# A change to a kernel

A Trainium2 kernel in Tile. Each change is traced through the code before it is run; then its result is given, and at the end why.

## The inputs

From the reference program:

~~~python
D_MODEL = 1024
BATCH = 1
SEQ = 512
DEPTH = 2
CHUNK = 64
N_A_LAYERS = DEPTH // 2
N_B_LAYERS = DEPTH - N_A_LAYERS
A_HEADS = 8
A_KEY_DIM = 128
A_VAL_DIM = D_MODEL // A_HEADS
A_FORGET_DIM = A_HEADS * A_KEY_DIM
A_IN_DIM = 2 * A_FORGET_DIM + 2 * D_MODEL
B_HEADS = 16
B_HEAD_DIM = D_MODEL // B_HEADS
B_DIM = B_HEADS * B_HEAD_DIM
B_PAST_CHUNKS = 8
B_BAND = (B_PAST_CHUNKS + 1) * CHUNK
REL_CLIP = 256
N_REL = REL_CLIP + CHUNK
FFN_DIM = -(-8 * D_MODEL // (3 * 256)) * 256
NORM_EPS = 1e-6
N_MOD = 6
MASK_VALUE = -1e30
MIN_FORGET = 1e-30
kernel_name = "yoco_hgrn2_chunk_band_attention_trunk"
_drawn_inputs = setup_inputs
def setup_inputs(seed: int = 0) -> dict:
    key = jax.random.key(seed)
    ks = jax.random.split(key, 24)
    f32 = jnp.float32
    nrm = lambda k, shape, s: jax.random.normal(k, shape, f32) * s
    D = D_MODEL
    return {
        "x": nrm(ks[0], (BATCH, SEQ, D), 1.0),
        "c": nrm(ks[1], (BATCH, D), 1.0),
        "mod_w": nrm(ks[2], (DEPTH, D, N_MOD * D), 0.5 * D ** -0.5),
        "mod_b": nrm(ks[3], (DEPTH, N_MOD * D), 0.02),
        "norm_mix": 1.0 + nrm(ks[4], (DEPTH, D), 0.02),
        "norm_ffn": 1.0 + nrm(ks[5], (DEPTH, D), 0.02),
        "ffn_w_in": nrm(ks[6], (DEPTH, D, 2 * FFN_DIM), D ** -0.5),
        "ffn_w_out": nrm(ks[7], (DEPTH, FFN_DIM, D), FFN_DIM ** -0.5),
        "a_w_in": nrm(ks[8], (N_A_LAYERS, D, A_IN_DIM), D ** -0.5),
        "a_w_out": nrm(ks[9], (N_A_LAYERS, D, D), D ** -0.5),
        "a_lb": nrm(ks[10], (N_A_LAYERS, A_FORGET_DIM), 1.0),
        "a_out_norm": 1.0 + nrm(ks[11], (N_A_LAYERS, A_VAL_DIM), 0.02),
        "kv_norm": 1.0 + nrm(ks[12], (D,), 0.02),
        "kv_mod_w": nrm(ks[13], (D, 2 * D), 0.5 * D ** -0.5),
        "kv_mod_b": nrm(ks[14], (2 * D,), 0.02),
        "kv_w": nrm(ks[15], (D, 2 * B_DIM), D ** -0.5),
        "b_w_q": nrm(ks[16], (N_B_LAYERS, D, B_DIM), D ** -0.5),
        "b_w_o": nrm(ks[17], (N_B_LAYERS, B_DIM, D), B_DIM ** -0.5),
        "b_rel_bias": nrm(ks[18], (N_B_LAYERS, N_REL, B_HEADS), 0.5),
        "final_norm": 1.0 + nrm(ks[19], (D,), 0.02),
    }
def setup_inputs(seed=0):
    import zlib
    import numpy as np
    out = dict(_drawn_inputs(seed))
    spreads = {}
    factors = {'norm_mix': 8.0,
     'norm_ffn': 6.835,
     'a_out_norm': 8.0,
     'kv_norm': 8.0,
     'kv_mod_b': 8.0,
     'b_rel_bias': 2.705,
     'final_norm': 2.838}
    for name, (base, spread) in spreads.items():
        noise = np.random.default_rng([zlib.crc32(name.encode()), seed]).standard_normal(out[name].shape)
        drawn = base * np.exp(spread * noise) if base else spread * noise
        out[name] = __import__('jax').numpy.asarray(drawn.astype(out[name].dtype))
    for name, factor in factors.items():
        out[name] = (out[name] * factor).astype(out[name].dtype)
    return out
~~~

## The kernel

This version passes the check below. Parts that the changes do not touch are left out, as marked.

~~~python
from contextlib import ExitStack
from itertools import chain as _chain
import numpy as np
import concourse.bass as bass
import concourse.tile as tile
from concourse import mybir
from concourse._compat import with_exitstack
F32 = mybir.dt.float32
F32R = mybir.dt.float32r
U8 = mybir.dt.uint8
AF = mybir.ActivationFunctionType
ALU = mybir.AluOpType
P = 128
D = 1024
S = 512
KT = D // P
NB = S // P
FF = 2816
FT = FF // P
AH = 8
BH = 16
BD = 64
NREL = 320
EPS = 1e-6
NEG = -1e30
MIN_FORGET = 1e-30
C_C = 0
C_MB = 8
C_KVB = C_MB + 96
C_NM = C_KVB + 16
C_NF = C_NM + 16
C_KVN = C_NF + 16
C_FIN = C_KVN + 8
C_LB = C_FIN + 8
C_ON = C_LB + 8
NCOL = C_ON + 1
FAST = (1,)
PLAIN = 3
SPLIT_NOW = 4
CUT, WRITE_AT = 256, 11
FINE = (0, 1, 2, 4, 8, 16)
V1_AFTER, CREDIT, RATES = 1, 3.0, (3.5, 16, 2.0, 56, 1.5)
KEEP = 3
EARLY = (3, 5)
GATES = {1: (), 2: (0,), 3: (1, 2), 4: (3,)}
@with_exitstack
def trunk(ctx: ExitStack, tc: tile.TileContext, d, out):
    nc = tc.nc
    T, A, V, G = nc.tensor, nc.scalar, nc.vector, nc.gpsimd
    cst = ctx.enter_context(tc.tile_pool(name="cst", bufs=1))
    wp = ctx.enter_context(tc.tile_pool(name="wp", bufs=3))
    sm = ctx.enter_context(tc.tile_pool(name="sm", bufs=3))
    pp = ctx.enter_context(tc.tile_pool(name="pp", bufs=8, space=bass.MemoryType.PSUM))
    def bank(name):
        return pp.tile([P, S], F32, tag="ps", name=name)
    cols = cst.tile([P, NCOL], F32, tag="cols", name="cols")
    nc.sync.dma_start(cols, d["cols"])
    ident = cst.tile([P, P], F32, tag="ident", name="ident")
    nc.sync.dma_start(ident, d["ident"])
    h = [cst.tile([P, S], F32, tag=f"h{j}", name=f"h{j}") for j in range(KT)]
    for j in range(KT):
        nc.sync.dma_start(h[j], d["xT"][j * P:(j + 1) * P, :])
    ones = cst.tile([P, P], F32, tag="ones", name="ones")
    V.memset(ones, 1.0)
    mean_col = cst.tile([P, 1], F32, tag="mean", name="mean")
    V.memset(mean_col, 1.0 / D)
    eps = cst.tile([P, 1], F32, tag="eps", name="eps")
    V.memset(eps, EPS)
    nhalf = cst.tile([P, 8], F32, tag="nhalf", name="nhalf")
    V.memset(nhalf, -0.5)
    lb = cst.tile([P, AH], F32, tag="lb", name="lb")
    oml = cst.tile([P, AH], F32, tag="oml", name="oml")
    lbt = sm.tile([P, AH], F32, tag="lbt", name="lbt")
    V.tensor_sub(lbt, cols[:, C_LB:C_LB + AH], cols[:, C_LB:C_LB + AH])
    lbe = sm.tile([P, AH], F32, tag="lbe", name="lbe")
    A.activation(lbe, lbt, AF.Exp)
    lbr = sm.tile([P, AH], F32, tag="lbr", name="lbr")
    V.reciprocal(lbr, lbe)
    lbs = sm.tile([P, AH], F32, tag="lbs", name="lbs")
    V.tensor_mul(lbs, lbe, lbr)
    V.tensor_sub(lb, lbs, lbs)
    V.tensor_scalar(oml, lb, -1.0, 1.0, op0=ALU.mult, op1=ALU.add)
    cact = cst.tile([P, KT], F32, tag="cact", name="cact")
    csig = sm.tile([P, KT], F32, tag="csig", name="csig")
    A.activation(csig, cols[:, C_C:C_C + KT], AF.Sigmoid)
    V.tensor_mul(cact, cols[:, C_C:C_C + KT], csig)
    def split(raw, nk, n, nm, tag):
        wh = wp.tile([P, nk, n], F32R, tag=tag + "h", name=f"{nm}_h")
        wl = wp.tile([P, nk, n], F32R, tag=tag + "l", name=f"{nm}_l")
        A.activation(wh, raw, AF.Copy)
        V.tensor_sub(wl, raw, wh)
        return wh, wl
    plan = weight_plan(d)
    ready = {}
    shifts, partial = {}, {}
    state = {"loaded": 0, "split": 0, "used": 0}
    raws = {}
    LOAD_AHEAD, SPLIT_AHEAD = 2, 1
    def load(n):
        while state["loaded"] < min(n, len(plan)):
            key, src, nk, n_ = plan[state["loaded"]]
            nm = "_".join(str(x) for x in key)
            raws[key] = wp.tile([P, nk, n_], F32, tag="raw", name=f"r_{nm}")
            nc.sync.dma_start(raws[key], src)
            state["loaded"] += 1
    def fetch(i, ahead):
        load(i + LOAD_AHEAD + 1)
        while state["split"] < min(i + ahead + 1, len(plan)) and plan[state["split"]][0][-1] not in ("c1", "c2"):
            key, _, nk, n = plan[state["split"]]
            nm = "_".join(str(x) for x in key)
            raw = raws.pop(key)
            ready[key] = split(raw, nk, n, nm, "w")
            if key in shifts:
                sh = shifts[key]
                pa = sm.tile([P, P], F32, tag="wsh", name=f"wsh_{nm}", bufs=2)
                V.tensor_scalar_mul(pa, raw[:, 0, :], sh[:, 0:1])
                for kt in range(1, nk):
                    V.scalar_tensor_tensor(pa, raw[:, kt, :], sh[:, kt:kt + 1], pa, op0=ALU.mult, op1=ALU.add)
                partial[key] = pa
            state["split"] += 1
    def weight(key, ahead=SPLIT_AHEAD):
        assert plan[state["used"]][0] == key, (plan[state["used"]][0], key)
        fetch(state["used"], ahead)
        state["used"] += 1
        return ready.pop(key)
    def take(key):
        assert plan[state["used"]][0] == key, (plan[state["used"]][0], key)
        load(state["used"] + LOAD_AHEAD + 1)
        state["used"] += 1
        state["split"] = state["used"]
        return raws.pop(key)
    def mm3(ps, w, kt, u, start, stop):
        wh, wl = w
        uh, ul = u
        T.matmul(ps, wh[:, kt, :], uh, start=start, stop=False)
        T.matmul(ps, wh[:, kt, :], ul, start=False, stop=False)
        T.matmul(ps, wl[:, kt, :], uh, start=False, stop=stop)
    def proj(key, u, res, kts=range(KT)):
        w = weight(key)
        ps = bank("_".join(str(x) for x in key))
        for kt in range(KT):
            mm3(ps, w, kt, u[kt], kt == 0, kt == KT - 1)
            if kt == KT - 1:
                res.append(ps)
            yield
    def proj_tok(key, u, res):
        pss = [bank("_".join(str(x) for x in key) + f"_{b}") for b in range(NB)]
        for kp in range(KT // 2):
            wh, wl = weight(key + (kp,))
            for k2 in range(2):
                kt = 2 * kp + k2
                uh, ul = u[kt]
                for b in range(NB):
                    c = slice(b * P, (b + 1) * P)
                    T.matmul(pss[b], uh[:, c], wh[:, k2, :], start=kt == 0, stop=False)
                    T.matmul(pss[b], uh[:, c], wl[:, k2, :], start=False, stop=False)
                    T.matmul(pss[b], ul[:, c], wh[:, k2, :], start=False, stop=kt == KT - 1)
                    if kt == KT - 1 and b == NB - 1:
                        res += pss
                    yield
    def usplit(pool, tag, src, nm):
        uh = pool.tile([P, S], F32R, tag=tag + "h", name=nm + "h")
        ul = pool.tile([P, S], F32R, tag=tag + "l", name=nm + "l")
        A.activation(uh, src, AF.Copy)
        V.tensor_sub(ul, src, uh)
        return uh, ul
    def square_into(acc, j, nm, c=slice(0, S)):
        if j == 0:
            A.activation(acc[:, c], h[0][:, c], AF.Square)
            return
        sq = sm.tile([P, S], F32, tag="sq", name=f"{nm}_sq{j}_{c.start}", bufs=2)
        if j < KT - 1 or nm == "n0":
            A.activation(sq[:, c], h[j][:, c], AF.Square)
        else:
            V.tensor_mul(sq[:, c], h[j][:, c], h[j][:, c])
        V.tensor_add(acc[:, c], acc[:, c], sq[:, c])
    def mean_square(acc, nm, b0=0, b1=NB):
        pst = bank(f"{nm}_ss{b0}")
        for b in range(b0, b1):
            T.matmul(pst[:, b:b + 1], acc[:, b * P:(b + 1) * P], mean_col, start=True, stop=True)
        return pst
    def rstd(pst, nm, b0=0, b1=NB):
        n = b1 - b0
        ms = sm.tile([P, NB], F32, tag="ms", name=f"{nm}_ms{b0}")
        A.activation(ms[:, 0:n], pst[:, b0:b1], AF.Identity, bias=eps)
        rs = sm.tile([P, NB], F32, tag="rs", name=f"{nm}_rs{b0}")
        G.tensor_tensor(rs[:, 0:n], ms[:, 0:n], nhalf[:, 0:n], op=ALU.pow)
        return rs
    def bcast(rs, nm, b0=0, b1=NB):
        n = b1 - b0
        dg = sm.tile([P, NB, P], F32, tag="ut", name=f"{nm}_dg{b0}", bufs=2)
        rb = bank(f"{nm}_rb{b0}")
        for b in range(n):
            V.tensor_scalar_mul(dg[:, b, :], ident, rs[:, b:b + 1])
            T.matmul(rb[:, b * P:(b + 1) * P], ones, dg[:, b, :], start=True, stop=True)
        return rb[:, 0:n * P]
    def rstd_bcast(pst, nm, b0=0, b1=NB):
        return bcast(rstd(pst, nm, b0, b1), nm, b0, b1)
    def scaled(j, a, nm):
        uh = cst.tile([P, S], F32R, tag=f"uh{j}", name=f"{nm}h{j}", bufs=1)
        ul = cst.tile([P, S], F32R, tag=f"ul{j}", name=f"{nm}l{j}", bufs=1)
        state["scaled"] = A.activation(uh, h[j], AF.Identity, scale=a)
        V.scalar_tensor_tensor(ul, h[j], a, uh, op0=ALU.mult, op1=ALU.subtract)
        return uh, ul
    def early_pair(keys, us, acc, nm):
        ws = [weight(k) for k in keys]
        pss = [bank("e_" + "_".join(str(x) for x in k)) for k in keys]
        def go(k0, k1):
            for kt in range(k0, k1):
                for w, ps in zip(ws, pss):
                    mm3(ps, w, kt, us[kt], kt == 0, kt == KT - 1)
        go(0, EARLY[0])
        pst = mean_square(acc, nm)
        go(EARLY[0], EARLY[1])
        rb = rstd_bcast(pst, nm)
        go(EARLY[1], KT)
        pb = bank(nm + "_b")
        for i, k in enumerate(keys):
            T.matmul(pb[:, i:i + 1], partial.pop(k), ones[:, 0:1], start=True, stop=True)
        bs = sm.tile([P, 2], F32, tag="ebias", name=nm + "_bias")
        V.tensor_copy(bs, pb[:, 0:2])
        rbs = sm.tile([P, S], F32, tag="sq", name=nm + "_rbs", bufs=2)
        A.activation(rbs, rb, AF.Copy)
        outs = []
        for i, ps in enumerate(pss):
            t = sm.tile([P, S], F32, tag="et", name=f"{nm}_z{i}", bufs=2)
            V.tensor_mul(t, ps, rbs)
            outs.append((t, bs[:, i:i + 1]))
        return outs, rb
    def modulated(pool, tag, j, rb, a, sh, nm):
        t = sm.tile([P, S], F32, tag="ut", name=f"{nm}_t{j}", bufs=2)
        V.scalar_tensor_tensor(t, h[j], a, rb, op0=ALU.mult, op1=ALU.mult)
        uh = pool.tile([P, S], F32R, tag=f"{tag}h{j}", name=f"{nm}h{j}", bufs=1)
        ul = pool.tile([P, S], F32R, tag=f"{tag}l{j}", name=f"{nm}l{j}", bufs=1)
        state["modulated_act"] = A.activation(uh, t, AF.Identity, bias=sh)
        state["modulated"] = V.scalar_tensor_tensor(ul, t, sh, uh, op0=ALU.add, op1=ALU.subtract)
        return uh, ul
    def mod_vector(i, bcol, mc):
        raw = sm.tile([P, KT], F32, tag="mcol", name=f"mcol{i}", bufs=2)
        for j in range(KT):
            mw = mp.tile([P, D], F32, tag="mraw", name=f"mw{i}_{j}", bufs=2)
            nc.sync.dma_start(mw, d["modw"][i, j])
            with tc.issue_after(state["mods_after"].ins):
                V.scalar_tensor_tensor(mw, mw, 1.0, crow, op0=ALU.mult, op1=ALU.mult, accum_out=raw[:, j:j + 1])
            yield
        V.tensor_add(mc, raw, cols[:, bcol:bcol + KT])
    def drain(gen):
        for _ in gen:
            pass
    def gain_scale(gcol, sc, nm):
        a = cst.tile([P, KT], F32, tag=nm, name=nm)
        V.scalar_tensor_tensor(a, sc, 1.0, cols[:, gcol:gcol + KT], op0=ALU.add, op1=ALU.mult)
        return a
    def residual(j, ps, g, c=slice(0, S)):
        V.scalar_tensor_tensor(h[j][:, c], ps[:, c], g[:, j:j + 1], h[j][:, c], op0=ALU.mult, op1=ALU.add)
    def fast_inputs(fp, rb, a, sh, nm):
        his, los, ss = [], [], []
        for j in range(KT // 2):
            x = fp.tile([P, 4, S // 2], F32, tag=f"ab{j}", name=f"{nm}_x{j}")
            s = fp.tile([P, 4, S // 2], F32, tag=f"ab{4 + j}", name=f"{nm}_s{j}")
            hi = fp.tile([P, 8, S // 2], F32R, tag=f"uo{j}", name=f"{nm}_h{j}")
            lo = [cst.tile([P, 2, S // 2], F32R, tag=f"u{'hl'[q % 2]}{2 * j + q // 2}", name=f"{nm}_l{j}_{q}", bufs=1)
                  for q in range(4)]
            for e in range(2):
                k = 2 * j + e
                t = bank(f"{nm}_t{k}")
                q = slice(2 * e, 2 * e + 2)
                V.scalar_tensor_tensor(t, h[k], a[:, k:k + 1], rb, op0=ALU.mult, op1=ALU.mult)
                t = t.rearrange("p (a c) -> p a c", a=2)
                A.activation(hi[:, q, :], t, AF.Identity, bias=sh[:, k:k + 1])
                V.scalar_tensor_tensor(lo[e], t, sh[:, k:k + 1], hi[:, q, :], op0=ALU.add, op1=ALU.subtract)
                A.activation(x[:, q, :], t, AF.Identity, bias=sh[:, k:k + 1])
            G.tensor_tensor(s[:, 0, :], x[:, 0, :], x[:, 2, :], op=ALU.add)
            G.tensor_tensor(s[:, 2, :], x[:, 1, :], x[:, 0, :], op=ALU.subtract)
            G.tensor_tensor(s[:, 1, :], s[:, 0, :], x[:, 1, :], op=ALU.subtract)
            G.tensor_tensor(s[:, 3, :], x[:, 3, :], s[:, 1, :], op=ALU.subtract)
            his.append(hi)
            los.append(lo)
            ss.append(s)
        def sums(j):
            A.activation(his[j][:, 4:8, :], ss[j], AF.Copy)
            for q in range(2, 4):
                V.tensor_sub(los[j][q], ss[j][:, 2 * q - 4:2 * q - 2, :], his[j][:, 2 * q:2 * q + 2, :])
        return his, los, sums
    def ffn(layer, z0, u, g2, side, finish):
        nm = f"f{layer}"
        fast = layer in FAST
        with tc.tile_pool(name=nm, bufs=1) as fp:
            a = []
            raw_a = {}
            if fast:
                his, los, sums = fast_inputs(fp, *u, nm)
                def slot(j, s):
                    return his[j][:, s, :], los[j][s // 2][:, s % 2, :]
                u = [(his[k // 2][:, 2 * (k % 2):2 * (k % 2) + 2, :].rearrange("p a c -> p (a c)"),
                      los[k // 2][k % 2].rearrange("p a c -> p (a c)")) for k in range(KT)]
            def activated(n):
                if not fast or n < SPLIT_NOW:
                    return sm.tile([P, S], F32, tag="sq", name=f"{nm}_at{n}", bufs=2)
                g, e = divmod(n - SPLIT_NOW, 2)
                if e == 0:
                    raw_a[g] = fp.tile([P, 2, S], F32, tag=f"ab{g}", name=f"{nm}_ar{g}")
                return raw_a[g][:, e, :]
            def kept(n, at):
                a.append(usplit(fp, f"a{n}", at, f"{nm}_a{n}") if not fast or n < SPLIT_NOW else at)
            for n in range(PLAIN if fast else FT):
                sg = sm.tile([P, S], F32, tag="ut", name=f"{nm}_s{n}", bufs=2)
                at = activated(n)
                if n == 0:
                    (tg, bg), (tu, bu) = z0
                    A.activation(sg, tg, AF.Silu, bias=bg)
                    V.scalar_tensor_tensor(at, tu, bu, sg, op0=ALU.add, op1=ALU.mult)
                else:
                    res = []
                    drain(proj((nm, n, 0), u, res))
                    next(side, None)
                    next(side, None)
                    drain(proj((nm, n, 1), u, res))
                    next(side, None)
                    A.activation(sg, res[0], AF.Silu)
                    V.tensor_mul(at, res[1], sg)
                kept(n, at)
                if fast and n:
                    for j in range(2 * n - 2, 2 * n):
                        sums(j)
            if fast:
                fast_tiles(fp, nm, slot, activated, kept, side)
            room = [(f"uo{j}", 2) for j in range(4)] + [("x1", 1), ("x2", 1)] + [(f"ab{g}", 1) for g in range(9)]
            places = []
            def parts(k):
                if isinstance(a[k], tuple):
                    return a[k]
                if not places:
                    tag, m = room.pop(0)
                    t = fp.tile([P, 2 * m, S], F32R, tag=tag, name=f"{nm}_p{k}")
                    places.extend((t[:, 2 * i, :], t[:, 2 * i + 1, :]) for i in range(m))
                ah, al = places.pop(0)
                A.activation(ah, a[k], AF.Copy)
                V.tensor_sub(al, a[k], ah)
                a[k] = ah, al
                return a[k]
            chunks = ((0, 8), (8, 8), (16, 6))
            if fast:
                pss = [bank(f"{nm}_o{n}_0") for n in range(2)]
                for ci, (k0, nk) in enumerate(chunks):
                    ws = [weight((nm, "o", n, ci)) for n in range(2)]
                    for kt in range(nk):
                        k = k0 + kt
                        if k + 1 < FT:
                            parts(k), parts(k + 1)
                        for w, ps in zip(ws, pss):
                            mm3(ps, w, kt, a[k], k == 0, k == FT - 1)
                    next(side, None)
                    next(side, None)
                for n, ps in enumerate(pss):
                    residual(n, ps, g2)
                    later = finish(n, slice(0, S))
            for n in range(2 if fast else 0, KT):
                ws = []
                cuts = (slice(0, S),) if n < KT - 1 or not layer else (slice(0, CUT), slice(CUT, S))
                for c in cuts:
                    ps = bank(f"{nm}_o{n}_{c.start}")
                    for ci, (k0, nk) in enumerate(chunks):
                        if c.start == 0:
                            ws.append(weight((nm, "o", n, ci)))
                        for kt in range(nk):
                            k = k0 + kt
                            if c.start and k in later:
                                later.pop(k)()
                            mm3(ps[:, c], ws[ci], kt, [x[:, c] for x in a[k]], k == 0, k == FT - 1)
                        next(side, None)
                    residual(n, ps, g2, c)
                    later = finish(n, c)
            drain(side)
    def fast_tiles(fp, nm, slot, activated, kept, side):
        H = S // 2
        ops = {}
        def halves(key, raw, n_):
            wh = wp.tile([P, n_, 4, P], F32R, tag="wh", name=f"{key}_h")
            wl = wp.tile([P, n_, 4, P], F32R, tag="wl", name=f"{key}_l")
            A.activation(wh, raw, AF.Copy)
            V.tensor_sub(wl, raw, wh)
            return [(wh[:, i], wl[:, i]) for i in range(n_)]
        def prepare(n):
            m = f"{nm}_{n}"
            c1 = take((nm, n, "c1")).rearrange("p (o j) c -> p o j c", o=2)
            c2 = take((nm, n, "c2")).rearrange("p (o j) c -> p o j c", o=2)
            x1 = fp.tile([P, 2, 4, P], F32, tag="x1", name=f"{m}_x1")
            x2 = fp.tile([P, 2, 4, P], F32, tag="x2", name=f"{m}_x2")
            b11, b21, b22, b12 = c1[:, 0], c1[:, 1], c2[:, 0], c2[:, 1]
            t2, t1, t3, t4 = x1[:, 0], x1[:, 1], x2[:, 0], x2[:, 1]
            ops[n, 1], ops[n, 2] = halves(f"{m}_w1", c1, 2)
            V.tensor_sub(t1, b12, b11)
            V.tensor_sub(t2, b22, t1)
            yield
            ops[n, 6], ops[n, 5] = halves(f"{m}_w2", x1, 2)
            V.tensor_sub(t3, b22, b12)
            V.tensor_sub(t4, b21, t2)
            yield
            ops[n, 7], ops[n, 4] = halves(f"{m}_w3", x2, 2)
            yield
            ops[n, 3], = halves(f"{m}_w4", c2[:, 0:1], 1)
            yield
        def stream():
            for n in range(PLAIN, FT):
                yield from prepare(n)
        def product(n, i, ps, s, start, stop):
            wh, wl = ops.pop((n, i))
            for j in range(4):
                uh, ul = slot(j, s)
                f = start and j == 0
                T.matmul(ps, wh[:, j, :], uh, start=f, stop=False, skip_group_check=True)
                T.matmul(ps, wh[:, j, :], ul, start=False, stop=False, skip_group_check=True)
                T.matmul(ps, wl[:, j, :], uh, start=False, stop=stop and j == 3, skip_group_check=True)
        chunks = stream()
        done = {"n": 0}
        def ahead(upto):
            while done["n"] < upto and next(chunks, chunks) is not chunks:
                done["n"] += 1
        AHEAD = 2
        for i, n in enumerate(range(PLAIN, FT)):
            at = activated(n)
            r1, r2, r3 = (bank(f"{nm}_r{q}_{n}")[:, 0:H] for q in (1, 2, 3))
            pu = sm.tile([P, 2, H], F32, tag="ut", name=f"{nm}_pu{n}", bufs=2)
            qu = sm.tile([P, 2, H], F32, tag="et", name=f"{nm}_qu{n}", bufs=2)
            p1, u2, p5, u3 = pu[:, 0, :], pu[:, 1, :], qu[:, 0, :], qu[:, 1, :]
            row1, row2 = at[:, H:S], at[:, 0:H]
            ahead(4 * i + 1 + AHEAD)
            product(n, 1, r1, 1, True, True)
            A.activation(p1, r1, AF.Copy)
            product(n, 2, r3, 3, True, True)
            ahead(4 * i + 2 + AHEAD)
            V.tensor_add(p1, r3, p1)
            A.activation(p1, p1, AF.Silu)
            product(n, 6, r1, 5, False, True)
            A.activation(u2, r1, AF.Copy)
            product(n, 5, r2, 4, True, True)
            A.activation(p5, r2, AF.Copy)
            ahead(4 * i + 3 + AHEAD)
            product(n, 7, r1, 6, False, True)
            A.activation(u3, r1, AF.Copy)
            ahead(4 * i + 4 + AHEAD)
            product(n, 3, r2, 7, False, True)
            V.tensor_add(row2, u3, p5)
            V.tensor_add(row1, r2, u2)
            V.tensor_mul(row1, row1, p1)
            product(n, 4, r1, 2, False, True)
            A.activation(p5, r1, AF.Silu)
            V.tensor_mul(row2, row2, p5)
            kept(n, at)
            next(side, None)
        fetch(state["used"] - 1, 1)
    mods = ctx.enter_context(ExitStack())
    mp = mods.enter_context(tc.tile_pool(name="mods", bufs=2))
    crow = mp.tile([P, D], F32, tag="crow", name="crow", bufs=1)
    mix = ctx.enter_context(ExitStack())
    hp = mix.enter_context(tc.tile_pool(name="hgrn", bufs=1))
    up = cst
    acc = sm.tile([P, S], F32, tag="nacc", name="acc0", bufs=1)
    first = [bank(f"first{i}") for i in range(6)]
    NDEF, FB_AT = 6, 6
    fall = hp.tile([P, 5, 6, P], F32, tag="vt", name="fall")
    fraw, mrow, wfs, u, us_t = {}, {}, {}, {}, {}
    def load_mod(j, v):
        if v and j < 4:
            mrow[j, v] = hp.tile([P, D], F32, tag=("ks", "f")[j % 2], name=f"mrow{v}_{j}", bufs=2)
        elif v and j in (4, 6):
            t = hp.tile([P, 2, D], F32, tag="qq", name=f"mrow{v}_{j}", bufs=2)
            mrow[j, 1], mrow[(5, 1) if j == 4 else (6, 0)] = t[:, 0, :], t[:, 1, :]
        elif j == 7 or not v and j in (3, 5):
            mrow[j, v] = mp.tile([P, D], F32, tag="mraw", name=f"mrow{v}_{j}", bufs=2)
        elif not v and j < NDEF:
            mrow[j, v] = hp.tile([P, D], F32, tag="f" if j == 1 else "ks", name=f"mrow{v}_{j}", bufs=2)
        nc.sync.dma_start(mrow[j, v], d["modw"][v, j])
    def load_first(j):
        if j < 5:
            fraw[j] = fall[:, j]
        elif j == 5:
            fraw[j] = hp.tile([P, 6, P], F32, tag="a256", name=f"first_r{j}")
        else:
            fraw[j] = wp.tile([P, 6, P], F32, tag="raw", name=f"first_r{j}")
        nc.sync.dma_start(fraw[j], d["a_first"][j])
    def mod_entry(j, v):
        raw = sm.tile([P, 1], F32, tag=f"m{v}", name=f"m{v}_{j}", bufs=4)
        mw = mrow.pop((j, v))
        V.scalar_tensor_tensor(mw, mw, 1.0, crow, op0=ALU.mult, op1=ALU.mult, accum_out=raw)
        r = sm.tile([P, 1], F32, tag=f"a{v}", name=f"a{v}_{j}", bufs=KT)
        if v:
            V.scalar_tensor_tensor(r, raw, cols[:, C_NM + j:C_NM + j + 1], gb[:, j:j + 1], op0=ALU.mult, op1=ALU.add)
        else:
            V.tensor_add(r, raw, cols[:, C_MB + j:C_MB + j + 1])
        return r
    def high(j):
        wfs[j] = [wp.tile([P, 6, P], F32R, tag="w" + x, name=f"first{j}_{x}") for x in "hl"]
        A.activation(wfs[j][0], fraw[j], AF.Copy)
    def low(j):
        V.tensor_sub(wfs[j][1], fraw[j], wfs[j][0])
    def prepare(j, a):
        if j:
            high(j)
        if j < NDEF:
            t = hp.tile([P, S], F32, tag=f"on{j}", name=f"u0_t{j}")
            us_t[j] = t
        else:
            t = sm.tile([P, S], F32, tag="ut", name=f"u0_t{j}", bufs=2)
        V.scalar_tensor_tensor(t, h[j], a, rb, op0=ALU.mult, op1=ALU.mult)
        if j < NDEF:
            uh = up.tile([P, S], F32R, tag=f"uh{j}", name=f"u00h{j}", bufs=1)
            ul = up.tile([P, S], F32R, tag=f"ul{j}", name=f"u00l{j}", bufs=1)
# ... lines 510 to 514 left out
        else:
            sh = mod_entry(j, 0)
            low(j)
            shifted(j, t, sh)
    def shifted(j, t, sh):
        uh = up.tile([P, S], F32R, tag=f"uh{j}", name=f"u0h{j}", bufs=1)
        ul = up.tile([P, S], F32R, tag=f"ul{j}", name=f"u0l{j}", bufs=1)
        A.activation(uh, t, AF.Identity, bias=sh)
        V.scalar_tensor_tensor(ul, t, sh, uh, op0=ALU.add, op1=ALU.subtract)
        u[j] = (uh, ul)
    def first_mm(j):
        for i in range(6):
            mm3(first[i], wfs[j], i, u[j], j == 0, j == KT - 1)
    vectors = ("sh1", "sc1", "g1", "sc2", "sh2", "g2", "sh1b", "sc1b", "g1b", "sh2b", "sc2b", "g2b", "shk", "sck")
    mod = {v: cst.tile([P, KT], F32, tag=f"mod_{v}", name=f"mod_{v}") for v in vectors[2:]}
    def mod_vectors(names):
        return _chain.from_iterable(mod_vector(vectors.index(v), C_MB + 8 * vectors.index(v), mod[v]) for v in names)
    def gates(p, zs):
        qq, f = early.get(p) or (hp.tile([P, 2, 2, S], F32, tag="qq", name=f"qq{p}", bufs=2),
                                 hp.tile([P, 2, S], F32, tag="f", name=f"f{p}", bufs=2))
        ks = hp.tile([P, 2, S], F32, tag="ks", name=f"ks{p}", bufs=2)
        sqs = []
        for e in range(2):
            hd = 2 * p + e
            sq = hp.tile([P, S], F32, tag="sgq", name=f"sgq{hd}", bufs=2)
            sqs.append(sq)
            if hd < 3:
                zf, q = f[:, e, :], qq[:, 0, e, :]
                bz, nbz, bq = (fb[:, r, c:c + 1] for r, c in ((0, 2 * hd), (1, 2 * hd), (0, 2 * hd + 1)))
                A.activation(sq, q, AF.Sigmoid, bias=bq)
                A.activation(ks[:, e, :], zf, AF.Sigmoid, scale=-1.0, bias=nbz)
                A.activation(f[:, e, :], zf, AF.Sigmoid, bias=bz)
            else:
                zf, q = zs[hd]
                A.activation(sq, q, AF.Sigmoid)
                A.activation(f[:, e, :], zf, AF.Sigmoid)
                A.activation(ks[:, e, :], zf, AF.Sigmoid, scale=-1.0)
        for e in range(2):
            hd = 2 * p + e
# ... lines 554 to 568 left out
    def core(p, qq, ks, f):
        qp = qq[:, 1]
        af = hp.tile([P, 2 * NB, 32], F32, tag="af", name=f"af{p}", bufs=1)
        G.memset(af, 0.0)
        mflat = af.rearrange("p n c -> p (n c)")
        def totals(hh, t):
            n = S // hh
            t2 = t.rearrange("p (n c) -> p n c", c=2)
            tn = hp.tile([P, n], F32, tag=f"t{hh}", name=f"t{p}_{hh}", bufs=1)
            V.tensor_mul(tn, t2[:, :, 0], t2[:, :, 1])
            return tn
        def advance(hh, t):
            n = S // hh
            t2 = t.rearrange("p (n c) -> p n c", c=2)
            qv = qp.rearrange("p e (n c) -> p (e n) c", c=2 * hh)[:, :, hh:2 * hh]
            kv = ks.rearrange("p e (n c) -> p (e n) c", c=2 * hh)[:, :, 0:hh]
            V.tensor_mul(qv, qv, t2[:, :, 0:1].to_broadcast([P, n, hh]))
            V.tensor_mul(kv, kv, t2[:, :, 1:2].to_broadcast([P, n, hh]))
        t = f.rearrange("p e s -> p (e s)")
        ps = bank(f"fine{p}_0")
# ... lines 589 to 614 left out
        ps = bank(f"l32_{p}")
# ... lines 616 to 629 left out
        ps = bank(f"l64_{p}")
# ... lines 631 to 639 left out
        ps = bank(f"l128_{p}")
        a128 = hp.tile([P, 2, 2, P], F32, tag="a128", name=f"a128_{p}", bufs=1)
# ... lines 642 to 649 left out
        a256 = hp.tile([P, 2, 2, 256], F32, tag="a256", name=f"a256_{p}", bufs=1)
# ... lines 651 to 657 left out
        ss = hp.tile([P, 2 * NB], F32, tag="oss", name=f"oss{p}", bufs=2)
        pso = []
        for e in range(2):
# ... lines 661 to 672 left out
            for j in range(NB):
                sq = hp.tile([P, P], F32, tag="osq", name=f"osq{hd}_{j}", bufs=2)
                A.activation(sq, po[:, j * P:(j + 1) * P], AF.Square,
                             accum_out=ss[:, e * NB + j:e * NB + j + 1])
        ms = hp.tile([P, 2 * NB], F32, tag="oms", name=f"oms{p}", bufs=2)
        V.tensor_scalar(ms, ss, 1.0 / P, EPS, op0=ALU.mult, op1=ALU.add)
        rs = hp.tile([P, 2 * NB], F32, tag="ors", name=f"ors{p}", bufs=2)
        G.tensor_tensor(rs, ms, nhalf, op=ALU.pow)
        yield
        oes = []
        for e in range(2):
            hd = 2 * p + e
            oe = sm.tile([P, NB, P], F32, tag="et", name=f"oe{hd}", bufs=2)
# ... lines 686 to 697 left out
    CORE_STEPS = 13
    def gated(hd, sg):
        V.scalar_tensor_tensor(on[hd], on[hd], cols[:, C_ON:C_ON + 1], sg, op0=ALU.mult, op1=ALU.mult)
    def ysplit(hd):
        if hd % 4 == 0:
            ybuf["q"] = hp.tile([P, 4, S], F32R, tag="qq", name=f"yq{hd}", bufs=2)
        if hd % 4 < 2:
            e = 2 * (hd % 4)
            yh, yl = ybuf["q"][:, e, :], ybuf["q"][:, e + 1, :]
        else:
            t = hp.tile([P, 2, S], F32R, tag="ks" if hd % 4 == 2 else "f", name=f"yt{hd}", bufs=2)
            yh, yl = t[:, 0, :], t[:, 1, :]
        A.activation(yh, on[hd], AF.Copy)
        V.tensor_sub(yl, on[hd], yh)
        y.append((yh, yl))
# ... lines 713 to 717 left out
    def value_half(x):
        pss = []
        yield from proj_tok(("av", x), u, pss)
        if not x:
            vt.append(hp.tile([P, NB, D], F32, tag="vt", name="vt"))
        for b in range(NB):
            A.activation(vt[0][:, b, x * S:(x + 1) * S], pss[b], AF.Copy)
    vt = []
    def output_gate(hd):
        res = []
        yield from proj(("g", hd), u, res)
        sg = hp.tile([P, S], F32, tag="sgq", name=f"sgg{hd}", bufs=2)
        A.activation(sg, res[0], AF.Silu)
        if hd < 6:
            gated(hd, sg)
        else:
            late.append((hd, sg))
        yield
# ... lines 736 to 755 left out
    late = []
    side = mod_vectors(("g1", "sc2", "sh2"))
# ... lines 758 to 763 left out
    def push(upto):
        nonlocal pos
        while pos < upto:
            if next(fill, fill) is fill:
                pos = 1 << 30
                return
            pos += 1
            if pos > 49 and pos % 7 == 0:
                next(side, None)
    with tc.manual_schedule():
# ... lines 774 to 780 left out
        for r in range(2):
            dc = hp.tile([P, NB, P], F32, tag=f"on{6 + r}", name=f"dc{r}")
# ... lines 783 to 786 left out
        gb = cst.tile([P, KT], F32, tag="gb", name="gb")
# ... lines 788 to 796 left out
        for _ in range(KEEP):
# ... lines 798 to 800 left out
        rb = bcast(rs, "n0")
# ... lines 802 to 812 left out
        pa = hp.tile([P, 6, P], F32, tag="ad", name="first_pa")
        shs = {0: mod_entry(0, 0)}
        def complete(k):
            if k + 1 < NDEF:
                shs[k + 1] = mod_entry(k + 1, 0)
            shifted(k, us_t[k], shs[k])
        def shift_sums(k):
            if k:
                V.scalar_tensor_tensor(pa, fraw[k], shs[k], pa, op0=ALU.mult, op1=ALU.add)
            else:
                V.tensor_scalar_mul(pa, fraw[0], shs[0])
        early = {p: (hp.tile([P, 2, 2, S], F32, tag="qq", name=f"qq{p}", bufs=2),
                     hp.tile([P, 2, S], F32, tag="f", name=f"f{p}", bufs=2)) for p in range(2)}
        def evacuate(i):
            hd = i // 2
            A.activation(early[hd // 2][1][:, hd % 2, :] if i % 2 == 0 else early[hd // 2][0][:, 0, hd % 2, :],
                         first[i], AF.Copy)
# ... lines 830 to 835 left out
        for k in range(KT):
# ... lines 837 to 846 left out
            if k == FB_AT:
# ... lines 848 to 850 left out
                fb = cst.tile([P, 2, 6], F32, tag="fb", name="fb")
# ... lines 852 to 858 left out
    masks = hp.tile([P, len(FINE), 256], U8, tag="masks", name="masks")
    mraw = hp.tile([P, len(FINE), 32], F32, tag="mraw", name="mraw")
# ... lines 861 to 863 left out
    on = [hp.tile([P, S], F32, tag=f"on{i}", name=f"on{i}") for i in range(AH)]
    ad = hp.tile([P, 2, NB, P], F32, tag="ad", name="ad")
# ... lines 866 to 868 left out
        for i, _ in enumerate(core(p, *gate[p])):
# ... lines 870 to 876 left out
        w, ps = weight(("ao", n)), bank(f"ao_{n}")
        part.append((w, ps))
        for kt in range(KT - 2):
            mm3(ps, w, kt, y[kt], kt == 0, False)
    for hd, sg in late:
        gated(hd, sg)
        ysplit(hd)
    acc = sm.tile([P, S], F32, tag="nacc", name="acc1", bufs=1)
# ... lines 885 to 903 left out
    z0, rb = early_pair((("f0", 0, 0), ("f0", 0, 1)), us, acc, "n1")
# ... lines 905 to 907 left out
    side = mod_vectors(("g2", "sck", "shk", "sc1b", "sh1b", "g1b", "sc2b", "sh2b", "g2b"))
    acc = sm.tile([P, S], F32, tag="nacc", name="acc2", bufs=1)
    us = []
    a_kv = cst.tile([P, KT], F32, tag="a_kv", name="a_kv")
    def finish(n, c):
        if n == 0:
            V.scalar_tensor_tensor(a_kv, mod["sck"], 1.0, cols[:, C_KVN:C_KVN + KT], op0=ALU.add, op1=ALU.mult)
        square_into(acc, n, "n2")
        us.append(scaled(n, a_kv[:, n:n + 1], "us2"))
# ... lines 917 to 920 left out
    z0, rb = early_pair((("k", 0), ("k", 1)), us, acc, "n2")
    ukv = [modulated(up, "u", j, rb, a_kv[:, j:j + 1], mod["shk"][:, j:j + 1], "ukv") for j in range(KT)]
    with tc.tile_pool(name="attn", bufs=1) as ap:
        uq = [modulated(ap, "uq", j, rb, a_q[:, j:j + 1], mod["sh1b"][:, j:j + 1], "uq") for j in range(KT)]
        vtb = ap.tile([P, NB, D], F32, tag="vtb", name="vtb")
        NWB = 4
        wb = [ap.tile([P, S], F32, tag=f"wb{i}", name=f"wb{i}") for i in range(NWB)]
# ... lines 928 to 932 left out
        def qk(p):
# ... lines 934 to 944 left out
            ka = ap.tile([P, S], F32R, tag="ka", name=f"ka{p}", bufs=2)
            kb = ap.tile([P, S], F32R, tag="kb", name=f"kb{p}", bufs=2)
            kl = ap.tile([P, S], F32R, tag="kl", name=f"kl{p}", bufs=2)
# ... lines 948 to 956 left out
            ta = ap.tile([P, S], F32R, tag="ta", name=f"ta{p}", bufs=2)
            tb = ap.tile([P, S], F32R, tag="tb", name=f"tb{p}", bufs=2)
# ... lines 959 to 964 left out
        def bvalue_half(x):
            pss = []
            yield from proj_tok(("bv", x), ukv, pss)
            for b in range(NB):
                A.activation(vtb[:, b, x * S:(x + 1) * S], pss[b], AF.Copy)
        def scores(hd, i):
# ... lines 971 to 977 left out
            s = sm.tile([P, S], F32, tag=("sq", "ut")[i % 2], name="sb" + nm, bufs=2)
            st = ap.tile([P, 4], F32, tag="st", name="st" + nm, bufs=4)
# ... lines 980 to 986 left out
        def transposes(hd, i, s):
            if i == 0:
                pts[hd] = ap.tile([P, 1664], F32, tag="pt", name=f"pt{hd}", bufs=3)
# ... lines 990 to 999 left out
        def output(p):
# ... lines 1001 to 1006 left out
            if p < KT - 2:
                if p < KT - 4:
                    t = ap.tile([P, S], F32, tag=f"oraw{p}", name=f"oraw{p}")
                else:
                    t = sm.tile([P, S], F32, tag="et", name=f"oraw{p}", bufs=2)
# ... lines 1012 to 1015 left out
        def osplit(j, src):
            uh = ap.tile([P, S], F32R, tag=f"uqh{j}", name=f"oh{j}", bufs=1)
            ul = ap.tile([P, S], F32R, tag=f"uql{j}", name=f"ol{j}", bufs=1)
            A.activation(uh, src, AF.Copy)
            V.tensor_sub(ul, src, uh)
            y[j] = (uh, ul)
# ... lines 1022 to 1041 left out
        live = {}
# ... lines 1043 to 1064 left out
        acc = sm.tile([P, S], F32, tag="nacc", name="acc3", bufs=1)
# ... lines 1066 to 1083 left out
        z0, rb = early_pair((("f1", 0, 0), ("f1", 0, 1)), us, acc, "n3")
# ... lines 1085 to 1088 left out
    acc = sm.tile([P, S], F32, tag="nacc", name="acc4", bufs=1)
    def finish(n, c):
# ... lines 1091 to 1095 left out
        def mean():
            got["rs"] = rstd(mean_square(acc, "n4", b0, b1), "n4", b0, b1)
        def write():
# ... lines 1099 to 1101 left out
            for j in range(0, KT, per):
                if j % 4:
                    yo = sm.tile([P, per, m], F32, tag="et", name=f"yo{j}_{b0}", bufs=2)
                else:
                    yo = wp.tile([P, per, m], F32, tag="raw", name=f"yo{j}_{b0}")
# ... lines 1107 to 1115 left out
def weight_plan(d):
    plan = []
    one = lambda key, src, nk=KT: plan.append((key, src, nk, P))
    def tok(key, src):
        for kp in range(KT // 2):
            plan.append((key + (kp,), src[kp], 2, S))
    def ffn(layer):
        nm = f"f{layer}"
        for n in range(FT):
            for v in range(2):
                key = ("c1", "c2")[v] if layer in FAST and n >= PLAIN else v
                one((nm, n, key), d["ffn_in"][layer, n, v])
        chunks = tuple(enumerate(((0, 8), (8, 8), (16, 6))))
        first = 2 if layer in FAST else 0
        order = [(n, c) for c in chunks for n in range(first)] + [(n, c) for n in range(first, KT) for c in chunks]
        for n, (ci, (k0, nk)) in order:
            one((nm, "o", n, ci), d["ffn_out"][layer, n, :, k0:k0 + nk, :], nk)
    tok(("av", 0), d["a_v"][0])
    for p, hds in ((1, (3,)), (2, (4, 5)), (3, (6, 7))):
        if p == 2:
            tok(("av", 1), d["a_v"][1])
        for hd in GATES[p]:
            one(("g", hd), d["a_g"][hd])
        for hd in hds:
            one(("zf", hd), d["a_zq"][hd - 3, 0])
            one(("q", hd), d["a_zq"][hd - 3, 1])
    for hd in GATES[4] + (4, 5, 6, 7):
        one(("g", hd), d["a_g"][hd])
    for n in range(KT):
        one(("ao", n), d["a_out"][n])
    ffn(0)
    one(("k", 0), d["b_k"][0])
    one(("k", 1), d["b_k"][1])
    tok(("bv", 0), d["b_v"][0])
    for p in range(KT):
        if p >= 2:
            one(("k", p), d["b_k"][p])
        one(("bq", p), d["b_q"][p])
        if p == V1_AFTER:
            tok(("bv", 1), d["b_v"][1])
    for n in range(KT):
        one(("bo", n), d["b_o"][n])
    ffn(1)
    return plan
def _blocks(w, nk=None):
    k, n = w.shape
    return np.ascontiguousarray(w.reshape(k // P, P, n // P, P).transpose(2, 1, 0, 3))
def _halves(w):
    k, n = w.shape
    return np.ascontiguousarray(w.reshape(k // 256, 2, P, n // S, S).transpose(3, 0, 2, 1, 4))
def _cols(v):
    return v.reshape(-1, P).T
def _layout(i):
# ... lines 1169 to 1187 left out
    for layer in FAST:
# ... lines 1189 to 1202 left out
    for hh in FINE:
# ... lines 1204 to 1207 left out
        ms.append(np.tile(m, (4, 1)))
    r["masks"] = np.ascontiguousarray(np.stack(ms, axis=1).astype(np.float32))
    return r
def kernel(**inputs):
# ... lines 1212 to 1217 left out
    for name, a in arrays.items():
        a = np.ascontiguousarray(a)
        feed[f"in_{name}"] = a
        d[name] = nc.dram_tensor(f"in_{name}", a.shape, mybir.dt.from_np(a.dtype), kind="ExternalInput").ap()
    out = nc.dram_tensor("out", (D, S), F32, kind="ExternalOutput").ap()
    with tile.TileContext(nc) as tc:
        trunk(tc, d, out)
    res = _bu.run_bass_kernel_spmd(nc, [feed], core_ids=[0])
    return np.ascontiguousarray(res.results[0]["out"].T).reshape(1, S, D)
~~~

## The check

Each version is built for the chip and then run in the instruction-level simulator with its race detector on. The run must end, and the outputs must be finite and agree with the reference within bounds. A version can fail by a data race, a semaphore race, a deadlock, NaN or inf, wrong values, a read of memory that it has not written, or a refusal by the build. The simulator fills memory that was never written with NaN and refuses most reads of bytes that still belong to an earlier tile. Tile gives a tile its slot at its first write; tiles of one tag take their slots in the order in which the code first writes them, while other ready work may be reordered; a deadlock over slots is found when the kernel is built.

## Change 1, to the kernel above

~~~diff
--- before.py
+++ after.py
@@ -35,8 +35,7 @@
 C_ON = C_LB + 8
 NCOL = C_ON + 1
 FAST = (1,)
-PLAIN = 3
-SPLIT_NOW = 4
+PLAIN = 4
 CUT, WRITE_AT = 256, 11
 FINE = (0, 1, 2, 4, 8, 16)
 V1_AFTER, CREDIT, RATES = 1, 3.0, (3.5, 16, 2.0, 56, 1.5)
@@ -84,11 +83,17 @@
     csig = sm.tile([P, KT], F32, tag="csig", name="csig")
     A.activation(csig, cols[:, C_C:C_C + KT], AF.Sigmoid)
     V.tensor_mul(cact, cols[:, C_C:C_C + KT], csig)
-    def split(raw, nk, n, nm, tag):
+    def by_transfer(key):
+        return key[0] in [f"f{layer}" for layer in FAST] and key[1] == PLAIN - 1
+    def split(raw, nk, n, nm, tag, key):
         wh = wp.tile([P, nk, n], F32R, tag=tag + "h", name=f"{nm}_h")
         wl = wp.tile([P, nk, n], F32R, tag=tag + "l", name=f"{nm}_l")
         A.activation(wh, raw, AF.Copy)
-        V.tensor_sub(wl, raw, wh)
+        if by_transfer(key):
+            A.activation(wl, raw, AF.Copy, scale=-1.0)
+            G.dma_start(out=wl, in_=raw, accum_op=ALU.add)
+        else:
+            V.tensor_sub(wl, raw, wh)
         return wh, wl
     plan = weight_plan(d)
     ready = {}
@@ -105,11 +110,13 @@
             state["loaded"] += 1
     def fetch(i, ahead):
         load(i + LOAD_AHEAD + 1)
+        if i + ahead + 1 < len(plan) and by_transfer(plan[i + ahead + 1][0]):
+            ahead += 1
         while state["split"] < min(i + ahead + 1, len(plan)) and plan[state["split"]][0][-1] not in ("c1", "c2"):
             key, _, nk, n = plan[state["split"]]
             nm = "_".join(str(x) for x in key)
             raw = raws.pop(key)
-            ready[key] = split(raw, nk, n, nm, "w")
+            ready[key] = split(raw, nk, n, nm, "w", key)
             if key in shifts:
                 sh = shifts[key]
                 pa = sm.tile([P, P], F32, tag="wsh", name=f"wsh_{nm}", bufs=2)
@@ -254,33 +261,42 @@
     def residual(j, ps, g, c=slice(0, S)):
         V.scalar_tensor_tensor(h[j][:, c], ps[:, c], g[:, j:j + 1], h[j][:, c], op0=ALU.mult, op1=ALU.add)
     def fast_inputs(fp, rb, a, sh, nm):
-        his, los, ss = [], [], []
-        for j in range(KT // 2):
-            x = fp.tile([P, 4, S // 2], F32, tag=f"ab{j}", name=f"{nm}_x{j}")
-            s = fp.tile([P, 4, S // 2], F32, tag=f"ab{4 + j}", name=f"{nm}_s{j}")
-            hi = fp.tile([P, 8, S // 2], F32R, tag=f"uo{j}", name=f"{nm}_h{j}")
-            lo = [cst.tile([P, 2, S // 2], F32R, tag=f"u{'hl'[q % 2]}{2 * j + q // 2}", name=f"{nm}_l{j}_{q}", bufs=1)
-                  for q in range(4)]
-            for e in range(2):
-                k = 2 * j + e
-                t = bank(f"{nm}_t{k}")
-                q = slice(2 * e, 2 * e + 2)
-                V.scalar_tensor_tensor(t, h[k], a[:, k:k + 1], rb, op0=ALU.mult, op1=ALU.mult)
-                t = t.rearrange("p (a c) -> p a c", a=2)
-                A.activation(hi[:, q, :], t, AF.Identity, bias=sh[:, k:k + 1])
-                V.scalar_tensor_tensor(lo[e], t, sh[:, k:k + 1], hi[:, q, :], op0=ALU.add, op1=ALU.subtract)
-                A.activation(x[:, q, :], t, AF.Identity, bias=sh[:, k:k + 1])
-            G.tensor_tensor(s[:, 0, :], x[:, 0, :], x[:, 2, :], op=ALU.add)
-            G.tensor_tensor(s[:, 2, :], x[:, 1, :], x[:, 0, :], op=ALU.subtract)
-            G.tensor_tensor(s[:, 1, :], s[:, 0, :], x[:, 1, :], op=ALU.subtract)
-            G.tensor_tensor(s[:, 3, :], x[:, 3, :], s[:, 1, :], op=ALU.subtract)
-            his.append(hi)
-            los.append(lo)
-            ss.append(s)
-        def sums(j):
-            A.activation(his[j][:, 4:8, :], ss[j], AF.Copy)
-            for q in range(2, 4):
-                V.tensor_sub(los[j][q], ss[j][:, 2 * q - 4:2 * q - 2, :], his[j][:, 2 * q:2 * q + 2, :])
+        H = S // 2
+        his = [fp.tile([P, 8, H], F32R, tag=f"uo{j}", name=f"{nm}_h{j}") for j in range(KT // 2)]
+        los = [[cst.tile([P, 2, H], F32R, tag=f"u{'hl'[q % 2]}{2 * j + q // 2}", name=f"{nm}_l{j}_{q}", bufs=1)
+                for q in range(4)] for j in range(KT // 2)]
+        xs = [fp.tile([P, 4, 2, H], F32, tag=f"xs{g}", name=f"{nm}_x{g}") for g in range(2)]
+        ss = [fp.tile([P, 4, 2, H], F32, tag=f"xs{2 + g}", name=f"{nm}_s{g}") for g in range(2)]
+        s1 = cst.tile([P, KT // 2], F32, tag=f"{nm}_sh1", name=f"{nm}_sh1")
+        sp = sh.rearrange("p (j e) -> p j e", e=2)
+        V.tensor_add(s1, sp[:, :, 0], sp[:, :, 1])
+        for k in range(KT):
+            j, e = divmod(k, 2)
+            q = slice(2 * e, 2 * e + 2)
+            t = xs[j // 2][:, q, j % 2, :]
+            hv = h[k].rearrange("p (a c) -> p a c", a=2)
+            V.scalar_tensor_tensor(t, hv, a[:, k:k + 1], rb.rearrange("p (a c) -> p a c", a=2), op0=ALU.mult, op1=ALU.mult)
+            A.activation(his[j][:, q, :], t, AF.Identity, bias=sh[:, k:k + 1])
+            V.scalar_tensor_tensor(los[j][e], t, sh[:, k:k + 1], his[j][:, q, :], op0=ALU.add, op1=ALU.subtract)
+            if k in (1, 3):
+                fetch(state["used"], (k + 1) // 2)
+        def sums(g, late):
+            x, y = xs[g], ss[g]
+            if not late:
+                V.tensor_add(y[:, 0], x[:, 0], x[:, 2])
+                V.tensor_sub(y[:, 1], y[:, 0], x[:, 1])
+                for j in (2 * g, 2 * g + 1):
+                    for q, b in ((0, s1[:, j:j + 1]), (1, sh[:, 2 * j + 1:2 * j + 2])):
+                        v, u_ = y[:, q, j % 2, :], his[j][:, 4 + q, :]
+                        A.activation(u_, v, AF.Identity, bias=b)
+                        V.scalar_tensor_tensor(los[j][2][:, q, :], v, b, u_, op0=ALU.add, op1=ALU.subtract)
+                return
+            V.tensor_sub(y[:, 2], x[:, 1], x[:, 0])
+            V.tensor_sub(y[:, 3], x[:, 3], y[:, 1])
+            for j in (2 * g, 2 * g + 1):
+                v, u_ = y[:, 2:4, j % 2, :], his[j][:, 6:8, :]
+                A.activation(u_, v, AF.Copy)
+                V.tensor_sub(los[j][3], v, u_)
         return his, los, sums
     def ffn(layer, z0, u, g2, side, finish):
         nm = f"f{layer}"
@@ -288,6 +304,7 @@
         with tc.tile_pool(name=nm, bufs=1) as fp:
             a = []
             raw_a = {}
+            FIRST = FT - 16
             if fast:
                 his, los, sums = fast_inputs(fp, *u, nm)
                 def slot(j, s):
@@ -295,14 +312,15 @@
                 u = [(his[k // 2][:, 2 * (k % 2):2 * (k % 2) + 2, :].rearrange("p a c -> p (a c)"),
                       los[k // 2][k % 2].rearrange("p a c -> p (a c)")) for k in range(KT)]
             def activated(n):
-                if not fast or n < SPLIT_NOW:
+                if not fast or n == FT - 1:
                     return sm.tile([P, S], F32, tag="sq", name=f"{nm}_at{n}", bufs=2)
-                g, e = divmod(n - SPLIT_NOW, 2)
+                g, e = divmod(n, 2) if n < FIRST else divmod(n - FIRST, 4)
                 if e == 0:
-                    raw_a[g] = fp.tile([P, 2, S], F32, tag=f"ab{g}", name=f"{nm}_ar{g}")
-                return raw_a[g][:, e, :]
+                    tag, m = (f"ab{g}", 2) if n < FIRST else (f"xs{g}", 4)
+                    raw_a[n] = fp.tile([P, m, S], F32, tag=tag, name=f"{nm}_ar{n}")
+                return raw_a[n - e][:, e, :]
             def kept(n, at):
-                a.append(usplit(fp, f"a{n}", at, f"{nm}_a{n}") if not fast or n < SPLIT_NOW else at)
+                a.append(at if fast else usplit(fp, f"a{n}", at, f"{nm}_a{n}"))
             for n in range(PLAIN if fast else FT):
                 sg = sm.tile([P, S], F32, tag="ut", name=f"{nm}_s{n}", bufs=2)
                 at = activated(n)
@@ -315,17 +333,19 @@
                     drain(proj((nm, n, 0), u, res))
                     next(side, None)
                     next(side, None)
+                    if fast and n in (2, 3):
+                        sums(1, n == 3)
                     drain(proj((nm, n, 1), u, res))
                     next(side, None)
                     A.activation(sg, res[0], AF.Silu)
                     V.tensor_mul(at, res[1], sg)
                 kept(n, at)
-                if fast and n:
-                    for j in range(2 * n - 2, 2 * n):
-                        sums(j)
+                if fast and n in (1, 2):
+                    sums(0, n == 2)
             if fast:
                 fast_tiles(fp, nm, slot, activated, kept, side)
-            room = [(f"uo{j}", 2) for j in range(4)] + [("x1", 1), ("x2", 1)] + [(f"ab{g}", 1) for g in range(9)]
+            room = [("sp0", 1), ("sp1", 1)] + [(f"uo{j}", 2) for j in range(4)] + [("x1", 1), ("x2", 1)]
+            room += [(f"ab{g}", 1) for g in range(FIRST // 2)] + [(f"xs{g}", 2) for g in range(4)]
             places = []
             def parts(k):
                 if isinstance(a[k], tuple):
~~~

### Trace

1. The diff, in order.
   - Constants: `PLAIN` goes from 3 to 4 and `SPLIT_NOW` goes away.
   - `split` gains `key`. For key[1] == 3 of "f1", `wl` comes from an ACT write plus a GpSimd accumulating DMA.
   - `fetch` may split one further ahead (tags raw, wh, wl, 3 slots each).
   - `fast_inputs`: new SBUF tags xs0..xs3 and `f1_sh1`; the eight PSUM `t` banks and the GpSimd adds go.
   - `sums(g, late)` works in four calls.
   - `activated`/`kept`: all fast rows stay raw, in ab0..ab2, xs0..xs3 and one "sq" tile.
   - `room` gets sp0, sp1 and xs0..xs3.

2. `by_transfer` coverage. `key[1] == PLAIN - 1` gives 3, so only ("f1",3,0) and ("f1",3,1) match. ("f1","o",n,ci) has key[1] = "o". Every plan key has at least two parts, so the index never fails. `weight_plan` uses the same `PLAIN`, so "c1" begins at n = 4 and `stream` takes ("f1",4,"c1") first. The host layout of those blocks is in the left-out lines of `_layout`; nothing is claimed about it.

3. Value of the transferred low part. `A.activation(wl, raw, AF.Copy, scale=-1.0)` gives minus the rounded raw, which is -wh. `G.dma_start(out=wl, in_=raw, accum_op=ALU.add)` then gives raw - wh, as `V.tensor_sub` did. Is the engine legal? The Trainium skill's DMA page puts accumulate and cast on SWDGE only, and says a float32r destination always casts; the queue is GpSimd's. It does not say whether both may be in one transfer. Each partition moves one 4 KiB run of 1024 fp32, both operands in SBUF, and no address is named twice.

4. Ordering around that DMA. The same page warns that an accumulate reads its destination and writes it later, unprotected. Other accesses of wl: the ACT write before it, the matmuls `T.matmul(ps, wl[:, kt, :], uh, ...)` after it. Both go through the tile, so Tile's RAW/WAW tracking puts a semaphore before the DMA and its full count before the matmul. The source raw is not written until another tile takes the slot, which waits for the DMA as an accessor. No unordered pair remains.

5. `fetch` by hand. Let U be the index of ("f1",1,0); then U+2 = (2,0), U+4 = (3,0), U+5 = (3,1), U+6 = (4,"c1").
   - In `early_pair`, U is split already. At k = 1, `fetch(U, 1)` loads U+2 and splits U+1. At k = 3, `fetch(U, 2)` splits U+2 (plan[U+3] is (2,1), no extension).
   - wh slots: U+1 replaces U-2 and U+2 replaces U-1, whose matmuls were issued in `early_pair`.
   - `weight(U+2)`: plan[U+4] matches, ahead = 2; loaded through U+4, splits U+3 and U+4. U+4 replaces U+1, whose projection is finished in code order.
   - `weight(U+3)`: plan[U+5] matches; U+5 is loaded and split, replacing U+2, already used.
   - `weight(U+5)`: the loop meets "c1" and stops; it loads U+7 into the raw slot of U+4, after the DMA has read it.
   Three slots suffice and no pop misses its key.

6. The end of the stream: `fetch(state["used"] - 1, 1)` splits only plan[used], ("f1","o",0,0); plan[used+1] is "o" and does not extend.

7. `fast_inputs` arithmetic. x is now unshifted. The shifted sums are x0+x2 with shift sh[2j]+sh[2j+1], which is `s1[:, j]`; s0-x1 with shift sh[2j+1]; x1-x0 with 0; x3-s1 with 0. The code adds `s1[:, j:j+1]` for q = 0, `sh[:, 2*j+1:2*j+2]` for q = 1, and `AF.Copy` for the late pair. y[:, 1] in the late call is the unshifted one, matching unshifted x[:, 3]. The values agree with the old slots 4 to 7.

8. Shapes and operands. `xs[j // 2][:, q, j % 2, :]` is [128, 2, 256]; hv and rb are viewed the same way. The first VectorE instruction takes h from SBUF and rb from PSUM, one PSUM tensor, as the PSUM page permits. los[j][2][:, q, :] is [128, 256]; los[j][3] and his[j][:, 6:8, :] are [128, 2, 256]. All start at partition 0.

9. Is every slot 4..7 written before `product`? `sums(0, False)` comes after n = 1, `sums(1, False)` inside n = 2, `sums(0, True)` after n = 2, `sums(1, True)` inside n = 3. `fast_tiles` follows n = 3. y[:, 1] is written before each late call. The los tags uh/ul previously held `us`, whose last reads are in `early_pair`, so the late first writes of los[j][2..3] have nothing to wait for.

10. Raw rows. n = 0..5 go to ab0..ab2 in pairs; n = 6 gives divmod(0,4) and xs0; n = 13 gives xs1, e = 3; n = 20 gives xs3, e = 2; n = 21 is the "sq" tile. `raw_a[n - e]` keys 0, 2, 4, 6, 10, 14, 18, all set at e = 0. xs0 at n = 6 waits for the x readers in `sums(0, True)`, issued at n = 2; xs2 and xs3 at 14 and 18 wait on ss readers, also past.

11. Could `parts` deadlock by overwriting raw rows? Places: sp0 k0, sp1 k1, uo0..uo3 k2..9, x1 k10, x2 k11, ab0 k12, ab1 k13, ab2 k14, xs0 k15-16, xs1 k17-18, xs2 k19-20, xs3 k21. xs2 at 19 needs rows 14..17 split; they are. xs3 at 21 needs 18..20; they are, and 21 sits in "sq", so it does not wait on itself. The other "sq" users in `finish` come after parts(21). Capacity is 23 for 22 rows. That question ends without a cycle.

12. Space in fp: old 9×4 + 4×8 + 2×4 + 4×4 = 92 KiB; new 3×4 + 4×8 + 4×8 + 2×4 + 2×4 = 92 KiB. Only `f1_sh1` (16 bytes of data per partition) is added, in cst. The tiles per tag match: xs [4,2,256] and [4,512] are both 8 KiB.

13. Layer 0: `not fast` keeps the sq tile and `usplit`, so its path is unchanged.

14. Weighing: no printed line gives a race, a missing write or a slot cycle. The riskiest new access is the accumulating DMA into float32r `wl`; the ACT write and matmul reads of the same tile close its order, and its GpSimd queue fits the engine rule. A builder refusal of accumulate joined with the cast remains the chief doubt. The forecast is a pass.

Verdict before the run: it passes the check (chance of passing: 76 in 100).

### Result

The version passed the check. It also gave the right result on a Trainium2 chip.

## Why change 1 passed

A near version deadlocked:

~~~text
DeadlockException: Deadlock detected!
Tile f1_p21_11119 (needed by I-11120, InstActivation from kernel.py::365) is waiting for a slot of tag 'xs3' of pool 'f1' (bufs=1); all of that tag's slots are held by f1_ar18_10418.
Tile f1_o_3_0_h_11203 (needed by I-11205, InstActivation from kernel.py::91) is waiting for a slot of tag 'wh' of pool 'wp' (bufs=3); all of that tag's slots are held by f1_o_0_2_h_10999, f1_o_1_2_h_11075, f1_o_2_2_h_11173.
Tile r_f1_o_4_0_11260 (needed by I-11261, InstDMACopy from kernel.py::109) is waiting for a slot of tag 'raw' of pool 'wp' (bufs=3); all of that tag's slots are held by r_f1_o_3_0_11171, r_f1_o_3_1_11201, r_f1_o_3_2_11230.
[cut]
~~~

From that version to this one (the hunks that bear on the fault; 7 others are left out):

~~~diff
--- before.py
+++ after.py
@@ -312,5 +313,5 @@
                       los[k // 2][k % 2].rearrange("p a c -> p (a c)")) for k in range(KT)]
             def activated(n):
-                if not fast:
+                if not fast or n == FT - 1:
                     return sm.tile([P, S], F32, tag="sq", name=f"{nm}_at{n}", bufs=2)
                 g, e = divmod(n, 2) if n < FIRST else divmod(n - FIRST, 4)
~~~

The easiest place to break is in `parts`, where split rows go into slots that still hold raw rows. `room` supplies 2 + 8 + 2 + 3 + 8 = 23 places. Row 21 therefore takes the first pair of `xs3`, and `xs3` has one slot, held by `f1_ar18` (rows 18 and up).

In the near version `if not fast:` put row 21 into that tile too. `A.activation(ah, a[k], AF.Copy)` for k = 21 must then write `f1_p21` into the slot from which it reads. The old tile cannot be released before that read, and the new one needs the release first. The message names this pair: `f1_p21_11119` waits for tag `xs3`, held by `f1_ar18_10418`. The waits on `wh` and `raw` are likely a backlog: `f1_o_0_2` and `f1_o_1_2` cover rows 16 to 21 and need row 21.

Here `if not fast or n == FT - 1:` puts row 21 in an `sq` tile. When `xs3` is claimed, rows 18 to 20 have already been split, so `f1_ar18` can be released. The deciding rule comes from the code (one slot per tag) and the build message. Only one hunk is printed and it is enough to explain this cycle; the separate effect of the 7 left out was not run.

The trace in hindsight. Step 11 decided it: it placed p21 in `xs3`, noted that row 21 "sits in "sq", so it does not wait on itself", and counted 23 places for 22 rows, which recounts correctly. Step 10's tile keys, step 5's slot order and step 12's 92 KiB also recount. The result settles step 14's doubt that the build might refuse the accumulating DMA into float32r `wl`: it built, and the chip gave the right result. Step 2 left the host blocks in `_layout` open; the pass settles those too. Step 9's claim about `us` rests partly on left-out lines where layer 1's `us` is built.

To carry over. When split copies are placed into the slots of the raw rows they come from, list for each copy which raw rows its slot still holds, and check that its own source is not among them.
